# A change to a kernel

A Trainium2 kernel in raw Bass. Each change is traced through the code before it is run; then its result is given, and at the end why.

## The inputs

From the reference program:

~~~python
D_MODEL = 1024
BATCH = 1
SEQ = 1024
DEPTH = 1
CONV_WIDTH = D_MODEL
CONV_K = 3
N_Q_HEADS = 16
N_KV_HEADS = 4
HEAD_DIM = 64
ATTN_WIDTH = N_Q_HEADS * HEAD_DIM
KV_WIDTH = N_KV_HEADS * HEAD_DIM
WINDOW = 128
BLOCK = 128
N_BRANCHES = 2
EPS = 1e-6
NEG_INF = -1e30
IN_SIZES = (CONV_WIDTH, CONV_WIDTH, CONV_WIDTH, CONV_WIDTH,
            ATTN_WIDTH, KV_WIDTH, KV_WIDTH, ATTN_WIDTH,
            N_BRANCHES * D_MODEL)
IN_COLS = sum(IN_SIZES)
SPLIT_POINTS = tuple(int(c) for c in np.cumsum(IN_SIZES)[:-1])
N_MEM = 256
MIX_WIDTH = D_MODEL
POOL_WIDTH = MIX_WIDTH // 2
POOL_GROUPS = 4
POOL_GROUP_DIM = POOL_WIDTH // POOL_GROUPS
POOL_WINDOWS = (2, 4, 8, 16)
GLA_VALUE_WIDTH = MIX_WIDTH - POOL_WIDTH
GLA_KEY_WIDTH = GLA_VALUE_WIDTH // 2
GLA_HEADS = 4
GLA_DK = GLA_KEY_WIDTH // GLA_HEADS
GLA_DV = GLA_VALUE_WIDTH // GLA_HEADS
GLA_GATE_RANK = 16
GLA_GATE_NORMALIZER = 16.0
GLA_CHUNK = 64
OFF_Q = POOL_WIDTH
OFF_K = OFF_Q + GLA_KEY_WIDTH
XATTN_HEADS = 4
def setup_inputs(seed=0):
    out = dict(first_inputs(seed))
    for name, value in second_inputs(seed + 1).items():
        if name != "x":
            out[name + "_2"] = value
    return out
def setup_inputs(seed=0):
    import zlib
    import numpy as np
    out = dict(_drawn_inputs(seed))
    spreads = {}
    factors = {'q_norm_g': 8.0,
     'k_norm_g': 8.0,
     'sinks': 25.643,
     'gate_b': 8.0,
     'gk_b_2': 3.309,
     'gla_norm_w_2': 3.01,
     'norm_xattn_w_2': 8.0,
     'norm_mem_w_2': 7.201,
     'ffn_conv_b_2': 46.766,
     'norm_ffn_w_2': 8.0}
    for name, (base, spread) in spreads.items():
        noise = np.random.default_rng([zlib.crc32(name.encode()), seed]).standard_normal(out[name].shape)
        drawn = base * np.exp(spread * noise) if base else spread * noise
        out[name] = __import__('jax').numpy.asarray(drawn.astype(out[name].dtype))
    for name, factor in factors.items():
        out[name] = (out[name] * factor).astype(out[name].dtype)
    return out
~~~

## The kernel

This version passes the check below. Parts that the changes do not touch are left out, as marked.

~~~python
from contextlib import ExitStack
from itertools import accumulate
import concourse.bass as bass
from concourse import mybir
F32 = mybir.dt.float32
F32R = mybir.dt.float32r
U32 = mybir.dt.uint32
ALU = mybir.AluOpType
ACT = mybir.ActivationFunctionType
AX_X = mybir.AxisListType.X
P = 128
D = 1024
S = 1024
KT = D // P
HALF = 512
NB = S // P
# ... lines 17 to 20 left out
MEM = 256
# ... lines 22 to 25 left out
FF_TILES = FF // P
FF_GROUPS = (8, 8, 6)
# ... lines 28 to 51 left out
T_P = T_WO + 8
T_GL = T_P + 4
T_QK = T_GL + 1
T_V = T_QK + 4
T_R = T_V + 4
T_W2P = T_R + 4
T_WO2 = T_W2P + 8
T_XQ = T_WO2 + 8
# ... lines 60 to 67 left out
X_GROUPS = [(X_DENSE + _n, X_DENSE + _n + 1) for _n in range(16)]
T_XO = T_XQ + len(X_TILES)
T_FF = T_XO + 8
PLAIN = 3
T_DN = T_FF + 2 * PLAIN
T_LAST = T_DN + 8
# ... lines 74 to 80 stand in the diff
PCOL, _at = {}, 0
for _name, _n in PARAM_ROWS:
    PCOL[_name] = _at
    _at += _n
ROWS0 = _at
FFW = ROWS0
# ... lines 87 to 107 left out
def hybrid_then_mixer_kernel(nc, x, norm_g, w_in, conv_w, q_norm_g, k_norm_g, sinks, w_conv_out, w_attn_out,
# ... lines 109 to 113 left out
    with ctx:
# ... lines 115 to 121 left out
        A, B, C, DD, E = (base0 + n * BIG for n in range(5))
        WRING = base0 + 5 * BIG
# ... lines 124 to 131 left out
        whi = [at(f"whi{n}", [P, KT, P], F32R, WRING + (2 + n) * wbytes) for n in range(2)]
        wlo = [at(f"wlo{n}", [P, KT, P], F32R, WRING + (4 + n) * wbytes) for n in range(2)]
# ... lines 134 to 180 left out
        xraw = at("xraw", [P, NB, D], F32, C)
# ... lines 182 to 230 left out
        A, B, C, DD, E = C, DD, E, A, B
# ... lines 232 to 249 left out
        B, C = C, B
        resid = at("resid", [P, KT, S], F32, DD)
# ... lines 252 to 323 left out
        F_KEPT = [*range(8), *range(FF_TILES - FF_GROUPS[-1], FF_TILES)]
        fhi = {n: at(f"ffn_hi{n}", [P, S], F32R, f_at[n // 2] + 4096 * (n % 2)) for n in F_KEPT}
        flo = {n: at(f"ffn_lo{n}", [P, S], F32R, f_at[n // 2] + 8192 + 4096 * (n % 2)) for n in F_KEPT}
# ... lines 327 to 346 left out
        HB = NB // 2
        osq = at("out_square_sums", [P, NB, KT], F32, C + 8 * D)
        osum, oroot, oinv = (at(name, [P, NB], F32, C + 8 * D + 1024 + 32 * n)
# ... lines 350 to 355 left out
        def ps(n):
            return bank[n // 2][:, n % 2, :]
# ... lines 358 to 366 left out
        s_free = sem("acc_free")
# ... lines 368 to 428 left out
        s_fc = sem("out_copied")
        s_store = sem("out_stored")
# ... lines 431 to 496 left out
        s_out_normed = [sem(f"out_normed{n}") for n in range(2)]
        s_out_inverse = sem("out_inverse")
# ... lines 499 to 575 left out
        def _(sp):
# ... lines 577 to 581 left out
            def loads(t0, n, *srcs):
                m = len(srcs)
                with sp.Fori(0, n // m) as i:
                    for j, (w, c, step) in enumerate(srcs):
                        load(m * i + (t0 + j), (t0 + j) % 2, w[:, :, bass.ds(i * step + c, 1), :]
                             .rearrange("p k t n -> p k (t n)"))
# ... lines 588 to 660 left out
            loads(T_P, 4, (w2p, 0, 2), (w2p, 1, 2))
            load(T_GL, T_GL % 2, w2g[:, :, 0, :])
            loads(T_QK, 4, (w2q, 0, 2), (w2q, 1, 2))
            loads(T_V, 4, (w2v, 0, 2), (w2v, 1, 2))
            loads(T_R, 4, (w2r, 0, 2), (w2r, 1, 2))
            for t, w in ((T_W2P, tiles(w_out_2[0, 0:4 * P, :])), (T_WO2, tiles(w_out_2[0, 4 * P:8 * P, :]))):
                loads(t, 8, (w, 0, 2), (w, 1, 2))
            wq, wkv = tiles(xattn_wq_2[0]), tiles(xattn_wkv_2[0])
            for j in range(len(X_TILES) + KT):
                t = T_XQ + j
# ... lines 671 to 700 left out
            def next_pair(p, stored=None, last=False):
                sp.wait_ge(s_as, 4 * p + (AS0 + 4))
                sp.wait_ge(s_alo, 7 * p + (AHI0 + 3))
                if last:
                    load(T_DN, T_DN % 2, wd[:, :, 0, :])
                else:
                    load_gate(p + 1)
                if stored is not None and (not isinstance(p, int) or p):
                    store_f(stored)
                sp.wait_ge(s_alo, 7 * p + (AHI0 + 6))
                if last:
                    load(T_DN + 1, (T_DN + 1) % 2, wd[:, :, 1, :])
                else:
                    load_value(p + 1)
                if isinstance(p, int) and p == 0:
# ... lines 716 to 730 left out
            wd = tiles(ffn_w_down_2[0, 0:8 * P, :])
# ... lines 732 to 740 left out
            load(T_DN + 2, T_DN % 2, wd[:, :, 2, :])
            store_f(FF_TILES - 1)
            load(T_DN + 3, (T_DN + 1) % 2, wd[:, :, 3, :])
            loads(T_DN + 4, 4, (wd, 4, 2), (wd, 5, 2))
            wd1 = tiles(ffn_w_down_2[0, 8 * P:16 * P, :])
            wd = tiles(ffn_w_down_2[0, 16 * P:FF_TILES * P, :])
# ... lines 747 to 749 left out
            sp.wait_ge(s_wlo, T_LAST - 1)
            load_down(0, 0)
            sp.wait_ge(s_wlo, T_LAST)
            load_down(0, 1)
            for p in range(D_PAIRS):
# ... lines 755 to 758 left out
                else:
                    load(T_LAST, T_LAST % 2, wd[:, :, 0, :])
                sp.wait_ge(s_alo, DA0 + 7 * p + 6)
                if p < D_LAST:
                    load_down(p + 1, 1)
# ... lines 764 to 781 stand in the diff
            built.link(pool.memset(ident[:, :], 0.0))
            built.link(pool.affine_select(out=ident[:, :], in_=ident[:, :], compare_op=ALU.not_equal, fill=1.0,
                                          base=0, pattern=[[-1, P]], channel_multiplier=1))
            built.link(pool.memset(eps[:, :], EPS))
            built.link(pool.memset(ones[:, :], 1.0))
# ... lines 787 to 801 left out
            late = [(rows[0:4 * FF_TILES, 1, :], fw[0:4 * FF_TILES, :]),
                    (rows[0:2 * FF_TILES, 2, :], fw[4 * FF_TILES:6 * FF_TILES, :]),
                    (rows[2 * FF_TILES:4 * FF_TILES, 2, :], ffn_conv_b_2.rearrange("a (t n) -> (a t) n", n=P)),
                    (sink[:, :], sinks.broadcast_to([P, HEADS]))]
# ... lines 806 to 811 left out
            def sum_squares(n, f, buf):
                pool.wait_ge(s_sq, f + (8 * n + 1))
                if isinstance(f, int) and f == 0:
# ... lines 815 to 937 left out
            for n in range(4):
                if n:
                    pool.wait_ge(s_back, 16 * n)
                pool.dma_start(resid[:, 2 * n:2 * n + 2, :], spill_v[:, 2 * n:2 * n + 2, :]).then_inc(s_back, 16)
# ... lines 942 to 958 left out
            pool.wait_ge(s_acc, 2 * T_XQ)
# ... lines 960 to 1001 left out
            pool.wait_ge(s_acc, 2 * T_LAST)
# ... lines 1003 to 1009 left out
        def _(pe):
            def each(sem, base):
                return lambda k, h: None if h else (sem, base + k + 1)
            def dense(t, slot, hi, lo, k_tiles=KT, ready=None, free=None):
                pe.wait_ge(s_wlo, t + 1)
                for h in range(2):
                    pe.wait_ge(s_free, 2 * t + (h - 3 if free is None else free[h]))
                    acc = ps(2 * slot + h)
                    for k in range(k_tiles):
                        if ready is not None and ready(k, h) is not None:
                            pe.wait_ge(*ready(k, h))
                        xh, xl = hi[:, k, h * HALF:(h + 1) * HALF], lo[:, k, h * HALF:(h + 1) * HALF]
# ... lines 1022 to 1049 left out
            def turn_x(n):
                h, f = n // KT, n % KT
                pe.wait_ge(s_x[2 * h + f // 4], 16)
                acc = ring_bank(n)
# ... lines 1054 to 1056 left out
            def spread_r(h):
                acc = ring_bank(f"r{h}")
# ... lines 1059 to 1061 left out
            def key_step(t, n):
# ... lines 1063 to 1065 left out
                xh, xl = (x[:, k, h * HALF:(h + 1) * HALF] for x in (xhi, xlo))
# ... lines 1067 to 1169 left out
            def filler(first, end):
                for step in range(first, end):
# ... lines 1172 to 1176 left out
                    xh, xl = (x[:, k, h * HALF:(h + 1) * HALF] for x in (xhi, xlo))
# ... lines 1178 to 1210 left out
            def conv_product(a, b, to, p, q, inc=1):
# ... lines 1212 to 1220 left out
                for k in range(CHK):
                    if p == 0 and b == "t4":
                        pe.wait_ge(s_klo, FORM0 + 12 + k + 1)
                    xh, xl = cform_of(b, k)
# ... lines 1225 to 1255 left out
            def by_k(t, slot, hi, lo, order):
                pe.wait_ge(s_wlo, t + 1)
                pe.wait_ge(s_free, 2 * t - 2)
                for n, k in enumerate(order):
                    for h in range(2):
                        acc = ps(2 * slot + h)
                        xh, xl = hi[:, k, h * HALF:(h + 1) * HALF], lo[:, k, h * HALF:(h + 1) * HALF]
# ... lines 1263 to 1270 left out
            def y_product(a, b, to, p, q, inc=1):
# ... lines 1272 to 1278 left out
                for k in range(CHK):
                    if p == 0 and b in ("b11", "t4", "b22"):
                        pe.wait_ge(s_clo, {"b11": YB11, "t4": YT4, "b22": YB22}[b] + k + 1)
                    xh, xl = yfhi[b][:, k, :], yflo[b][:, k, :]
# ... lines 1283 to 1319 left out
            pe.wait_ge(s_wlo, T_GL + 1)
            for h in range(2):
                pe.wait_ge(s_free, 2 * T_GL + (h - 3))
# ... lines 1323 to 1354 left out
            def last_r_steps(h, steps):
                t, slot = T_W2P - 1, (T_W2P - 1) % 2
                for k in steps:
                    xh, xl = (x[:, k, h * HALF:(h + 1) * HALF] for x in (x2hi, x2lo))
# ... lines 1359 to 1362 left out
            def gla_turn(b):
# ... lines 1364 to 1366 left out
                if b >= 2:
                    pe.wait_ge(s_free, 2 * (T_W2P + b - 2) + 1)
# ... lines 1369 to 1422 left out
            def part(t, h, acc, hi, lo, sem, value, steps=range(4)):
                slot = t % 2
                pe.wait_ge(s_wlo, t + 1)
                for k in steps:
                    pe.wait_ge(sem, value if value else k + 1)
                    xh, xl = hi[:, k, h * HALF:(h + 1) * HALF], lo[:, k, h * HALF:(h + 1) * HALF]
# ... lines 1429 to 1437 left out
            pe.wait_ge(s_wlo, T_W2P)
            pe.wait_ge(s_free, 2 * T_W2P - 5)
            last_r_steps(0, range(KT)).then_inc(s_acc, 1)
            pe.wait_ge(s_gk_used, 8)
            pe.wait_ge(s_free, 2 * T_W2P - 2)
# ... lines 1443 to 1448 left out
            pe.wait_ge(s_free, 2 * T_W2P - 1)
            for b in range(NB):
# ... lines 1451 to 1456 left out
                if b == 2:
                    pe.wait_ge(s_free, 2 * T_W2P)
# ... lines 1459 to 1481 left out
            def mem_tile(t, slot):
                pe.wait_ge(s_wlo, t + 1)
                pe.wait_ge(s_free, 2 * t - 3)
                acc = ps(2 * slot)[:, 0:MEM]
# ... lines 1486 to 1490 left out
            def mem_v_out(t, slot, n):
                h = VO[n][0]
                pe.wait_ge(s_wlo, t + 1)
                pe.wait_ge(s_free, 2 * (T_XQ + X_TILES.index(("v", 2 * h + 1)) + 1))
# ... lines 1495 to 1529 left out
            def x_scores(u):
                h, j = u // 4, u % 4
                if j == 0:
                    for kind in ("q", "k"):
                        pe.wait_ge(s_free, 2 * (T_XQ + X_TILES.index((kind, 2 * h + 1)) + 1))
# ... lines 1535 to 1554 left out
            def first_out(h):
# ... lines 1556 to 1558 left out
                for k in range(KT):
                    if k == 6:
                        pe.wait_ge(s_x_pt_lo, 14 + 2 * h)
                    xh, xl = xphi[:, k, h * HALF:(h + 1) * HALF], xplo[:, k, h * HALF:(h + 1) * HALF]
# ... lines 1563 to 1586 left out
            def form_product(a, b, to, p, q, inc=1):
# ... lines 1588 to 1593 left out
                for k in range(HK):
                    if first and b == "t4":
                        pe.wait_ge(s_xlo, 36 + k + 1)
                    xh, xl = form_of(b, k)
# ... lines 1598 to 1626 left out
            def down_tile(t, slot, n0):
                pe.wait_ge(s_wlo, t + 1)
                for h in range(2):
                    pe.wait_ge(s_free, 2 * t + (h - 3))
                    for k in range(8):
                        pe.wait_ge(s_ffn_lo, n0 + k + 1)
                        xh, xl = fhi[n0 + k][:, h * HALF:(h + 1) * HALF], flo[n0 + k][:, h * HALF:(h + 1) * HALF]
                        pe.matmul(ps(2 * slot + h), whi[slot][:, k, :], xh, start=(k == 0), stop=False)
                        pe.matmul(ps(2 * slot + h), whi[slot][:, k, :], xl, start=False, stop=False)
                        last = pe.matmul(ps(2 * slot + h), wlo[slot][:, k, :], xh, start=False, stop=(k == 7))
                    last.then_inc(s_acc, 1)
            def first_down_tile():
                slot = T_DN % 2
                pe.wait_ge(s_wlo, T_DN + 1)
                for ks in (range(0, 6), range(6, 8)):
                    for h in range(2):
                        for k in ks:
                            pe.wait_ge(s_ffn_lo, k + 1)
                            xh, xl = fhi[k][:, h * HALF:(h + 1) * HALF], flo[k][:, h * HALF:(h + 1) * HALF]
                            pe.matmul(ps(2 * slot + h), whi[slot][:, k, :], xh, start=(k == 0), stop=False)
                            pe.matmul(ps(2 * slot + h), whi[slot][:, k, :], xl, start=False, stop=False)
                            last = pe.matmul(ps(2 * slot + h), wlo[slot][:, k, :], xh, start=False, stop=(k == 7))
# ... lines 1649 to 1654 left out
            def last_down_tile():
                t, slot = T_LAST - 1, (T_LAST - 1) % 2
                pe.wait_ge(s_wlo, t + 1)
                pe.wait_ge(s_free, 2 * t - 2)
                for k in range(8):
                    for h in range(2):
                        xh, xl = fhi[k][:, h * HALF:(h + 1) * HALF], flo[k][:, h * HALF:(h + 1) * HALF]
                        pe.matmul(ps(2 * slot + h), whi[slot][:, k, :], xh, start=(k == 0), stop=False)
                        pe.matmul(ps(2 * slot + h), whi[slot][:, k, :], xl, start=False, stop=False)
                        last = pe.matmul(ps(2 * slot + h), wlo[slot][:, k, :], xh, start=False, stop=(k == 7))
# ... lines 1665 to 1669 left out
            def down_product(a, b, to, p, q, inc=1):
# ... lines 1671 to 1673 left out
                if p == 0 and to == "x":
                    pe.wait_ge(s_free, 2 * T_LAST - 2)
                if p == 1 and to == "x":
                    pe.wait_ge(s_free, 2 * T_LAST)
                for k in range(CHK):
                    if p == 0 and b in ("b11", "t4", "b22"):
                        pe.wait_ge(s_clo, {"b11": DB11, "t4": DT4, "b22": DB22}[b] + k + 1)
                    xh, xl = dfhi[b][:, k, :], dflo[b][:, k, :]
                    pe.matmul(o, dahi[a][:, k, :], xh, start=(k == 0 and not onto), stop=False, skip_group_check=True)
                    pe.matmul(o, dahi[a][:, k, :], xl, start=False, stop=False, skip_group_check=True)
# ... lines 1684 to 1700 left out
                pe.wait_ge(s_cp, DCP + 3 * p + 3)
                down_product("a22", "t4", "y", p, q, 2 if last else 1)
                pe.wait_ge(s_c, DC + 5 * p + 1)
                down_product("s4", "b22", "z", p, q)
            down_product("a11", "b11", "x", 0, 0)
# ... lines 1706 to 1735 stand in the diff
                    pe.wait_ge(s_c, DC + 5 * (D_LAST - 1 + n) + 4)
# ... lines 1737 to 1743 stand in the diff
                pairs = (C_PAIRS if t >= T_YB else 0) + (Y_PAIRS if t >= T_WO else 0) + (FORM_PAIRS if t >= T_DN else 0) \
                    + (D_PAIRS if t >= T_LAST else 0)
# ... lines 1746 to 1752 stand in the diff
                act.wait_ge(s_w[slot], i * (8 * m) + 16 * (t0 // 2 + 1 + C_PAIRS + Y_PAIRS))
                act.wait_ge(s_acc, i * (2 * m) + 2 * (t0 - 1))
                act.activation(whi[slot][:, :, :], wraw[slot][:, :, :], ACT.Copy).then_inc(s_whi, 1)
            def root(n):
                act.wait_ge(s_sum, 8 * (n + 1))
                act.activation(sphi[:, :], ssum[:, :], ACT.Copy).then_inc(s_ssp, 1)
                for h in range(2):
                    act.wait_ge(s_ms, 2 * n + h + 1)
                    act.activation(ps(4 + h), ps(4 + h), ACT.Sqrt, bias=eps[:, 0:1], scale=1.0 / D)\
# ... lines 1762 to 1781 left out
            def x_square(b):
# ... lines 1783 to 1786 left out
                act.activation(sq[0][:, :], xraw[:, b, :], ACT.Square, accum_out=xss[:, b:b + 1]).then_inc(s_sq, 1)
            for n in range(2 * KT):
                h, f = n // KT, n % KT
                half = slice(h * HALF, (h + 1) * HALF)
                acc = ps(4 + ring.index(n) % 4)
                g = PCOL["norm_g"] + f
                act.wait_ge(s_xt, n + 1)
                last = act.activation(xhi[:, f, half], acc, ACT.Copy, scale=pcol[:, g:g + 1])
                if n % 2 and n < KT:
                    last = act.activation(xt32[:, f, half], acc, ACT.Copy)
# ... lines 1797 to 1801 left out
                if n == KT + 3 or n == 2 * KT - 1:
                    b = n - KT - 3
                    act.wait_ge(s_sq, b + 4)
                    act.activation(xroot[:, b:b + 4], xss[:, b:b + 4], ACT.Sqrt, bias=eps[:, 0:1],
                                   scale=1.0 / D).then_inc(s_rs, 1)
            act.wait_ge(s_acc, 3)
            split(2, 0)
            for t in range(2):
                act.wait_ge(s_free, 3 + t)
                act.activation(rk[t][:, :], kraw[:, t, :], ACT.Square).then_inc(s_ksq, 1)
# ... lines 1812 to 1819 left out
            def q_square(n, h):
# ... lines 1821 to 1824 left out
                act.activation(qsq[n % 2][:, h * HALF:(h + 1) * HALF], ps(2 * (t % 2) + h), ACT.Square)\
# ... lines 1826 to 1843 left out
            def query_root(i):
                act.wait_ge(s_qvar, i + 1)
                part = rq[:, :, i, :, :].rearrange("p b h s -> p b (h s)")
                act.activation(part, part, ACT.Sqrt, bias=eps[:, 0:1], scale=1.0 / DH).then_inc(s_qrs, 1)
# ... lines 1848 to 1851 left out
            zeros = ident[:, :].rearrange("p (a n) -> p a n", a=1).broadcast_to([P, KV, P])
            for t in range(2, T_F):
# ... lines 1854 to 1860 left out
                if t == 2:
                    for n in range(4):
                        act.wait_ge(s_kms, n + 1)
                        act.activation(rk[n // 2][:, (n % 2) * HALF:(n % 2 + 1) * HALF], ps(4 + n), ACT.Sqrt,
                                       bias=eps[:, 0:1], scale=1.0 / DH).then_inc(s_krs, 1)
# ... lines 1866 to 1893 left out
            def exps(u, par):
                act.wait_ge(s_neg, u + 1)
                for hh in range(4):
                    act.activation(Sx[par][:, hh, :], Sx[par][:, hh, :], ACT.Exp, bias=nm[par][:, hh:hh + 1],
                                   accum_out=sums[par][:, hh:hh + 1])
# ... lines 1899 to 1984 left out
            def conv_tap(b):
# ... lines 1986 to 1991 left out
                act.activation(tv[:, :], cu2[:, 0, 0:S], ACT.Copy, scale=pcol[:, c:c + 1]).then_inc(s_tap0, 1)
# ... lines 1993 to 2084 left out
            def gate_tanh(n):
# ... lines 2086 to 2088 left out
                act.activation(g, g, ACT.Tanh, scale=0.5, bias=hgb[:, c:c + 1]).then_inc(s_gt, 1)
# ... lines 2090 to 2205 left out
            def residual(n, t0, hi, g):
                with act.Fori(0, 4) as i:
                    for j in range(2):
# ... lines 2209 to 2211 left out
                        act.activation(hi[:, bass.ds(f, 1), :], resid[:, bass.ds(f, 1), :], ACT.Copy,
                                       scale=pcol[:, bass.ds(f + g, 1)]).then_inc(s_xhi, 1)
                        hold(act, s_sum, f + (8 * n - 1))
                        act.activation(sq[j][:, :].rearrange("p (a n) -> p a n", a=1), resid[:, bass.ds(f, 1), :],
                                       ACT.Square).then_inc(s_sq, 1)
# ... lines 2217 to 2222 left out
            act.wait_ge(s_free, 2 * (T_GL + 1))
# ... lines 2224 to 2231 left out
            def gate_exps(m):
# ... lines 2233 to 2236 left out
                for h in range(2):
# ... lines 2238 to 2241 left out
                    act.activation(ghalf[:, :], gsum[:, half], ACT.Exp, scale=1.0 / 16).then_inc(s_gk_exp, 1)
                    act.wait_ge(s_gk_used, n + 1)
                    act.activation(ghalf[:, :], gsum[:, half], ACT.Exp, scale=-1.0 / 16)
                    act.activation(gk[:, m, half], gk[:, m, half], ACT.Exp, scale=1.0 / 16).then_inc(s_gk_exp, 1)
# ... lines 2246 to 2283 left out
            def gla_root(b):
# ... lines 2285 to 2287 left out
                act.activation(groot[:, :], bank[2][:, 0, 2 * P:2 * P + 4], ACT.Sqrt, bias=eps[:, 0:1],
                               scale=1.0 / P).then_inc(s_gla_o_root, 1)
# ... lines 2290 to 2317 left out
            for h in range(4):
                last = act.activation(gdlo[:, h, :], ident[:, :], ACT.Copy, scale=ginvlo[:, h:h + 1])
# ... lines 2320 to 2323 left out
            for f in range(KT):
# ... lines 2325 to 2327 left out
                act.dma_start(spill_v[:, f, :], resid[:, f, :]).then_inc(s_x3_stored, 16)
                act.activation(x3hi[:, f, :], resid[:, f, :], ACT.Copy, scale=pcol[:, c:c + 1]).then_inc(s_xhi, 1)
                act.wait_ge(s_sum, f + 15)
                act.activation(sq[f % 2][:, :], resid[:, f, :], ACT.Square).then_inc(s_sq, 1)
            def x_q_hi(j, h):
                t, n = T_XQ + j, X_TILES[j][1]
                act.wait_ge(s_acc, 2 * t + h + 1)
                act.activation(xqhi[:, n, h * HALF:(h + 1) * HALF], ps(2 * (t % 2) + h), ACT.Copy).then_inc(s_xq_hi, 1)
            def x_tile(j):
                kind, n = X_TILES[j]
                t, slot = T_XQ + j, (T_XQ + j) % 2
# ... lines 2339 to 2361 left out
            for a in range(2):
                act.activation(R[:, :], mraw[:, a, :], ACT.Square, accum_out=stats[:, a:a + 1])\
                    .then_inc(s_mem_squared, 1)
                act.wait_ge(s_mem_squared, a + 1)
            act.activation(stats[:, 2:4], stats[:, 0:2], ACT.Sqrt, bias=eps[:, 0:1], scale=1.0 / D)\
                .then_inc(s_mem_squared, 1)
            split(T_XQ + 2, T_XQ % 2)
            x_q_hi(0, 1)
            act.wait_ge(s_ms, 6)
            act.activation(xroot3[:, :], ps(4)[:, 0:NB], ACT.Sqrt, bias=eps[:, 0:1], scale=1.0 / D).then_inc(s_rs, 2)
            act.wait_ge(s_mem_inverse, 2)
            for a in range(2):
                act.activation(mraw[:, a, :], mraw[:, a, :], ACT.Copy, scale=stats[:, 4 + a:5 + a])\
                    .then_inc(s_mem_scaled, 1)
            x_tile(1)
            for c in range(4):
                act.wait_ge(s_mem_turned, c + 1)
                for f in range(2 * c, 2 * c + 2):
                    last = act.activation(mthi[:, f, :], ps(4 + c)[:, (f % 2) * MEM:(f % 2 + 1) * MEM], ACT.Copy,
                                          scale=pcol[:, PCOL["norm_mem_w_2"] + f:PCOL["norm_mem_w_2"] + f + 1])
# ... lines 2382 to 2385 left out
            def x_exps(u):
# ... lines 2387 to 2390 left out
                for a in range(2):
                    b = 2 * j + a
                    last = act.activation(xsx[j % 2][:, a, :], ps(4 + j % 2)[:, a * MEM:(a + 1) * MEM], ACT.Exp,
                                          bias=nm[j % 2][:, a:a + 1], scale=xpos[:, b:b + 1],
                                          accum_out=sums[j % 2][:, a:a + 1])
# ... lines 2396 to 2403 left out
            def x3_back(h):
                if h:
                    act.wait_ge(s_x3_back, 16 * h)
                act.dma_start(resid[:, 2 * h:2 * h + 2, :], spill_v[:, 2 * h:2 * h + 2, :]).then_inc(s_x3_back, 16)
# ... lines 2408 to 2418 left out
            x_exps(4 * XHEADS - 1)
            x3_back(XHEADS - 1)
            x_turned_hi(4 * XHEADS - 2)
            split(T_XO + 1, (T_XO + 1) % 2)
            x_turned_hi(4 * XHEADS - 1)
# ... lines 2424 to 2445 stand in the diff
                first = isinstance(p, int) and p == 0
                src = {"a11": wraw[G0][:, 0:HK, :], "a12": wraw[G0][:, HK:KT, :], "a22": wraw[G1][:, HK:KT, :]}.get(name)
                if src is None:
                    ready = {"s1": 1, "s2": 2, "s4": 3, "s3": 4}
                    act.wait_ge(s_as, 4 * p + (AS0 + ready[name]))
# ... lines 2451 to 2465 left out
                elif name == "a11":
                    act.wait_ge(s_m, M0 + 1 if isinstance(p, int) and p == 1 else 7 * p + (M0 - 8))
# ... lines 2468 to 2473 left out
            def form_term(k, h):
                if k:
                    act.wait_ge(s_braw, BRAW0 + 4 * k - (0 if h else 3))
                act.activation(bx[h][:, :], resid[:, k, h * HALF:(h + 1) * HALF], ACT.Copy, scale=gain(k))\
# ... lines 2478 to 2488 left out
            def tap0(n, u, dst, c):
                if n is not None and (not isinstance(n, int) or n):
# ... lines 2491 to 2494 left out
                act.activation(dst[:, :], u[:, 0:S], ACT.Identity, bias=pcol[:, cut(n + (c + FFW + 6 * FF_TILES), 1)],
                               scale=pcol[:, cut(n + (c + FFW), 1)]).then_inc(s_tap0, 1)
# ... lines 2497 to 2520 left out
            def y_begin(p, q):
                act.wait_ge(s_m, M0 + 1 if isinstance(p, int) and p == 0 else 7 * p + (M0 - 1))
                if not isinstance(p, int) or p >= 2:
                    act.wait_ge(s_c, 4 * p + (R0 - 6))
                act.activation(ps(FORM_BANKS[q]["y"]), ps(FORM_BANKS[q]["x"]), ACT.Copy).then_inc(s_cp, 1)
            def copy_v(p, q, last=False):
                act.wait_ge(s_m, 7 * p + (M0 + (2 if last else 3)))
                if not isinstance(p, int) or p:
                    act.wait_ge(s_c, 4 * p + (R0 - 1))
                act.activation(vb[:, :], ps(FORM_BANKS[q]["y"]), ACT.Copy).then_inc(s_cp, 1)
            def copy_u3(p, q, last=False):
                act.wait_ge(s_m, 7 * p + (M0 + (4 if last else 5)))
                act.wait_ge(s_tap, 2 * p + (TAP0 + 2 * PLAIN - (0 if isinstance(p, int) and p == 0 else 1)))
                act.activation(uv[:, 2 + HALF:2 + S], ps(FORM_BANKS[q]["y"]), ACT.Copy).then_inc(s_cp, 1)
            def f_hi(n):
                o = n if n < 8 else n - N_LAST + 8
                act.wait_ge(s_x[o % 4], 16 * (o // 4 + 2))
                act.activation(fhi[n][:, :], fraw[n][:, :], ACT.Copy).then_inc(s_ffn_hi, 1)
# ... lines 2539 to 2612 left out
            def down_weight_hi(name, p):
# ... lines 2614 to 2621 left out
                if p == 0:
                    if name == "a11":
                        act.wait_ge(s_conv_stored, DST + 16 * CHK)
                    if name == "a12":
                        act.wait_ge(s_acc, 2 * T_LAST)
# ... lines 2627 to 2635 left out
            def down_y_begin(p, q):
                act.wait_ge(s_m, DM + (7 * p - 1 if p else 1))
                if p == 1:
                    act.wait_ge(s_free, 2 * T_LAST)
# ... lines 2640 to 2673 left out
            def down_step(p, q):
                down_weight_hi("s4", p)
                if p == D_LAST:
# ... lines 2677 to 2683 left out
                    split(T_LAST, T_LAST % 2)
# ... lines 2685 to 2687 left out
                    split(T_LAST + 1, (T_LAST + 1) % 2)
# ... lines 2689 to 2698 left out
                down_weight_hi("s1", p + 1)
                down_weight_hi("a12", p + 1)
                down_weight_hi("s2", p + 1)
                down_copy_u3(p, q)
                down_weight_hi("s3", p + 1)
                down_y_begin(p + 1, 1 - q)
# ... lines 2705 to 2712 stand in the diff
                if n == KT + 1:
                    result_root(0)
                if n == KT + 2:
# ... lines 2716 to 2725 stand in the diff
            def split(t, slot):
                dve.wait_ge(s_whi, t + 1)
                n = 4 if isinstance(t, int) and T_W2P <= t < T_XQ else KT
                if isinstance(t, int) and t == T_GL:
                    dve.tensor_tensor(whi[slot][:, :, 16:32], wraw[slot][:, :, 0:16],
                                      whi[slot][:, :, 0:16].bitcast(F32), ALU.subtract).then_inc(s_wlo, 1)
                    return
                dve.tensor_tensor(wlo[slot][:, 0:n, :], wraw[slot][:, 0:n, :], whi[slot][:, 0:n, :].bitcast(F32),
                                  ALU.subtract).then_inc(s_wlo, 1)
            def evac(t, h, slot, dst, parts=(0, P), bank_at=None):
                dve.wait_ge(s_acc, 2 * t + (h + 1))
                lo, hi = parts
                acc = ps(2 * slot + h if bank_at is None else bank_at)
                ins = dve.tensor_tensor(dst, acc[lo:hi, :], R[lo:hi, h * HALF:(h + 1) * HALF], ALU.mult)
# ... lines 2740 to 2754 left out
            def first_lower(n):
                h, f = n // KT, n % KT
                half = slice(h * HALF, (h + 1) * HALF)
                acc = ps(4 + ring.index(n) % 4)
                g = PCOL["norm_g"] + f
                dve.wait_ge(s_xh0, n + 1)
                dve.scalar_tensor_tensor(out=xlo[:, f, half], in0=acc, scalar=pcol[:, g:g + 1],
                                         in1=xhi[:, f, half].bitcast(F32), op0=ALU.mult, op1=ALU.subtract)\
                    .then_inc(s_xl0, 1)
                if n % 2 == 0 or n >= KT:
                    dve.tensor_copy(xt32[:, f, half], acc).then_inc(s_xc, 1)
            def first_diag(h):
                dve.wait_ge(s_rs, h + 1)
                blocks = slice(4 * h, 4 * h + 4)
                order.link(dve.reciprocal(xinv[:, blocks], xroot[:, blocks]))
                dve.tensor_tensor(xdiag[:, h, :, :], ident[:, :].rearrange("p (a n) -> p a n", a=1)
                                  .broadcast_to([P, 4, P]), xinv[:, blocks].rearrange("p (b a) -> p b a", a=1)
                                  .broadcast_to([P, 4, P]), ALU.mult).then_inc(s_sum, 4)
# ... lines 2773 to 2830 left out
            def query_var(i):
                dve.wait_ge(s_qsum_t, i + 1)
                sums_i = ps(SUM_BANKS[i])[:, 0:NB * 8].rearrange("p (b s h) -> p b h s", b=NB, s=2)
                for s in range(2):
                    last = dve.tensor_tensor(rq[:, :, i, :, s], sums_i[:, :, :, s],
                                             xinv2[:, :].rearrange("p (b a) -> p b a", a=1).broadcast_to([P, NB, 4]),
                                             ALU.mult)
                last.then_inc(s_qvar, 1)
            def query_inverse(i):
                dve.wait_ge(s_qrs, i + 1)
                part = rq[:, :, i, :, :].rearrange("p b h s -> p b (h s)")
                order.link(dve.reciprocal(part, part))
                order.link(dve.tensor_scalar(part, part, float(DH) ** -0.5, None, ALU.mult))
            def value_lo(c):
                dve.wait_ge(s_v, c + 1)
                blocks = vst[:, 1 + 2 * c:3 + 2 * c, :, :]
                dve.tensor_tensor(blocks[:, :, :, DH:P], ps(V_BANKS[c]).rearrange("p (b g n) -> p b g n", b=2, g=KV),
                                  blocks[:, :, :, 0:DH].bitcast(F32), ALU.subtract).then_inc(s_vlo, 1)
# ... lines 2849 to 3404 left out
            for h in range(2):
                evac(T_GL, h, T_GL % 2, glow[:, h * HALF:(h + 1) * HALF], (0, 32)).then_inc(s_free, 1)
# ... lines 3407 to 3480 left out
            evac(T_W2P - 1, 0, (T_W2P - 1) % 2, r32[:, 3, 0:HALF]).then_inc(s_free, 1)
# ... lines 3482 to 3506 left out
            def gla_diag(b):
# ... lines 3508 to 3523 left out
                dve.tensor_tensor(gdlo[:, :, :], eye, ginvlo[:, :].rearrange("p (h a) -> p h a", a=1)
                                  .broadcast_to([P, 4, P]), ALU.mult).then_inc(s_gla_diag, 1)
# ... lines 3526 to 3543 left out
            def add_result(t, f, h, acc):
                dve.wait_ge(s_acc, 2 * t + (h + 1))
                r = resid[:, f, h * HALF:(h + 1) * HALF]
                dve.tensor_tensor(r, acc, r, ALU.add).then_inc(s_free, 1)
# ... lines 3548 to 3550 left out
            evac(T_W2P - 1, 1, (T_W2P - 1) % 2, r32[:, 3, HALF:S]).then_inc(s_free, 1)
# ... lines 3552 to 3907 left out
            def down_weight_sum(name, p):
# ... lines 3909 to 3911 left out
                if name == "s1":
# ... lines 3913 to 3915 left out
                    else:
                        dve.wait_ge(s_acc, 2 * (T_LAST - 1))
                    ins = dve.tensor_tensor(to, a21, a22, ALU.add)
                if name == "s2":
# ... lines 3920 to 3922 left out
                    else:
                        dve.wait_ge(s_acc, 2 * T_LAST)
# ... lines 3925 to 3948 left out
            def z_add(p, q):
                dve.wait_ge(s_m, DM + 7 * p + (3 if p == D_LAST else 2))
                r = resid[:, 2 * p + 1, HALF:S]
                dve.tensor_tensor(r, ps(DBANKS[q]["z"]), r, ALU.add).then_inc(s_c, 1)
            def v_add(p):
                dve.wait_ge(s_cp, DCP + 3 * p + 2)
                r = resid[:, 2 * p, HALF:S]
                dve.tensor_tensor(r, vb[:, :], r, ALU.add).then_inc(s_c, 1)
            def u_add(p):
                dve.wait_ge(s_cp, DCP + 3 * p + 3)
                dve.wait_ge(s_c, DC + 5 * p + 1)
                r = resid[:, 2 * p + 1, HALF:S]
                dve.tensor_tensor(r, du3[:, :], r, ALU.add).then_inc(s_c, 1)
            def xy_add(p, q):
                dve.wait_ge(s_m, DM + 7 * p + 7)
                r = resid[:, 2 * p:2 * p + 2, 0:HALF]
                dve.tensor_tensor(r, bank[DBANKS[q]["x"] // 2][:, :, :], r, ALU.add).then_inc(s_c, 1)
            def z_last(p, q):
                dve.wait_ge(s_m, DM + 7 * p + 8)
                dve.wait_ge(s_c, DC + 5 * p + 4)
                r = resid[:, 2 * p, HALF:S]
# ... lines 3970 to 3991 left out
            def down_step(p, q):
# ... lines 3993 to 3995 left out
                if p == D_LAST:
# ... lines 3997 to 3999 left out
                    split(T_LAST, T_LAST % 2)
                    f_lo(N_LAST + 2)
                    f_lo(N_LAST + 3)
                    split(T_LAST + 1, (T_LAST + 1) % 2)
# ... lines 4004 to 4022 left out
                down_weight_lo("s2", p + 1)
                down_weight_lo("s3", p + 1)
                xy_add(p, q)
                down_weight_lo("a22", p + 1)
            for p in range(D_PAIRS):
# ... lines 4028 to 4045 stand in the diff
                dve.wait_ge(s_fc, KT * (h + 1))
            def result_norm(b, part=slice(0, D)):
# ... lines 4048 to 4065 stand in the diff
                if n == KT:
                    result_sum(0)
                if n == KT + 1:
                    result_inverse(0)
# ... lines 4070 to 4081 stand in the diff
        'norm_xattn_w_2', 'norm_mem_w_2', 'xattn_wq_2', 'xattn_wkv_2', 'xattn_wo_2', 'norm_ffn_w_2', 'ffn_w_up_2',
        'ffn_conv_w_2', 'ffn_conv_b_2', 'ffn_w_down_2', 'norm_final_w_2']
_OUTS = [((1, 1024, 1024), 'float32')]
def kernel(**inputs):
    import numpy as _np
# ... lines 4087 to 4101 left out
~~~

## The check

Each version is built for the chip and then run in the instruction-level simulator with its race detector on. The run must end, and the outputs must be finite and agree with the reference within bounds. A version can fail by a data race, a semaphore race, a deadlock, NaN or inf, wrong values, a read of memory that it has not written, or a refusal by the build. The simulator fills memory that was never written with NaN and refuses most reads of bytes that still belong to an earlier tile.

## Change 1, to the kernel above

~~~diff
--- before.py
+++ after.py
@@ -74,7 +74,9 @@
 D_PAIRS = KT // 2
 FORM_PAIRS = FF_TILES - PLAIN
 WEIGHT_ORDER = ("a11", "s1", "a12", "s2", "s3", "a22", "s4")
-T_END = T_LAST + 16
+PASSES = ((0, 4), (4, 2), (6, 2))
+PARTS = KT * len(PASSES)
+T_END = T_LAST + PARTS
 PARAM_ROWS = [("norm_g", 8), ("conv_w", 24), ("gate_b", 16), ("norm_mix_w_2", 8), ("pool_scale_2", 4),
               ("gk_b_2", 2), ("gla_norm_w_2", 1), ("norm_xattn_w_2", 8), ("norm_mem_w_2", 8),
               ("norm_ffn_w_2", 8)]
@@ -764,18 +766,18 @@
                 else:
                     load(T_LAST + 1, (T_LAST + 1) % 2, wd[:, :, 1, :])
             loads(T_LAST + 2, 6, (wd, 2, 2), (wd, 3, 2))
-            loads(T_LAST + 8, 8, (wd, 0, 2), (wd, 1, 2))
+            for n in range(1, len(PASSES)):
+                loads(T_LAST + KT * n, KT, (wd, 0, 2), (wd, 1, 2))
             out_v = out[0].rearrange("(b p) d -> p b d", p=P)
-            for b in range(NB):
-                if b == HB:
-                    for n in range(2):
-                        part = slice(n * HALF, (n + 1) * HALF)
-                        sp.wait_ge(s_out_normed[0], 3 + n)
-                        sp.dma_start(out_v[:, b, part], y[:, b, part]).then_inc(s_store, 16)
-                else:
-                    sp.wait_ge(s_out_normed[b % 2], 5 if b == 6 else b // 2 + 1)
-                    sp.dma_start(out_v[:, b, :], y[:, b, :]).then_inc(s_store, 16)
-            sp.wait_ge(s_store, 16 * (NB + 1))
+            for b in range(NB - 2):
+                sp.wait_ge(s_out_normed[b % 2], b // 2 + 1)
+                sp.dma_start(out_v[:, b, :], y[:, b, :]).then_inc(s_store, 16)
+            for n in range(2):
+                part = slice(n * HALF, (n + 1) * HALF)
+                for b in range(NB - 2, NB):
+                    sp.wait_ge(s_out_normed[b % 2], HB + n)
+                    sp.dma_start(out_v[:, b, part], y[:, b, part]).then_inc(s_store, 16)
+            sp.wait_ge(s_store, 16 * (NB + 2))
         @block.gpsimd
         def _(pool):
             built = Tally(pool, s_const)
@@ -1706,30 +1708,30 @@
             for p in range(D_PAIRS):
                 down_step(p, p % 2)
             def turn_result(n):
-                h, f = n // KT, n % KT
-                pe.wait_ge(s_free, 2 * (T_LAST + n) + (1 if n == 2 * KT - 1 else 2))
+                (b0, blocks), f = PASSES[n // KT], n % KT
+                pe.wait_ge(s_free, 2 * (T_LAST + n) + (1 if n == PARTS - 1 else 2))
                 if n >= 4:
                     pe.wait_ge(s_fc, n - 3)
-                for j in range(HB):
-                    b = HB * h + j
-                    if n == 2 * KT - 1 and j == 2:
+                for j in range(blocks):
+                    b = b0 + j
+                    if n == PARTS - 1 and j == 1:
                         pe.wait_ge(s_free, 2 * (T_LAST + n) + 2)
                     last = pe.transpose(ps(4 + n % 4)[:, j * P:(j + 1) * P], resid[:, f, b * P:(b + 1) * P],
                                         ident[:, :])
                 last.then_inc(s_ft, 1)
             def last_steps(n):
-                t, h, slot = T_LAST + n, n // KT, (T_LAST + n) % 2
+                (b0, blocks), slot = PASSES[n // KT], (T_LAST + n) % 2
+                acc, tokens = ps(2 * slot + n // KT % 2)[:, 0:blocks * P], slice(b0 * P, (b0 + blocks) * P)
                 for k in range(FF_GROUPS[-1]):
                     m = FF_TILES - FF_GROUPS[-1] + k
                     if n % KT == 0:
                         pe.wait_ge(s_ffn_lo, 8 + k + 1)
-                    xh, xl = fhi[m][:, h * HALF:(h + 1) * HALF], flo[m][:, h * HALF:(h + 1) * HALF]
-                    pe.matmul(ps(2 * slot + h), whi[slot][:, k, :], xh, start=(k == 0), stop=False)
-                    pe.matmul(ps(2 * slot + h), whi[slot][:, k, :], xl, start=False, stop=False)
-                    last = pe.matmul(ps(2 * slot + h), wlo[slot][:, k, :], xh, start=False,
-                                     stop=(k == FF_GROUPS[-1] - 1))
+                    xh, xl = fhi[m][:, tokens], flo[m][:, tokens]
+                    pe.matmul(acc, whi[slot][:, k, :], xh, start=(k == 0), stop=False)
+                    pe.matmul(acc, whi[slot][:, k, :], xl, start=False, stop=False)
+                    last = pe.matmul(acc, wlo[slot][:, k, :], xh, start=False, stop=(k == FF_GROUPS[-1] - 1))
                 last.then_inc(s_acc, 2)
-            for n in range(2 * KT):
+            for n in range(PARTS):
                 pe.wait_ge(s_wlo, T_LAST + n + 1)
                 pe.wait_ge(s_free, 2 * (T_LAST + n) - 2)
                 if n < 2:
@@ -1737,7 +1739,7 @@
                 last_steps(n)
                 if n:
                     turn_result(n - 1)
-            turn_result(2 * KT - 1)
+            turn_result(PARTS - 1)
         @block.scalar
         def _(act):
             def split(t, slot):
@@ -1746,7 +1748,7 @@
                 act.wait_ge(s_w[slot], 16 * (t // 2 + 1 + pairs))
                 if t >= 2:
                     act.wait_ge(s_acc, 2 * (t - 1))
-                n, m = 4 if T_W2P <= t < T_XQ else KT, 16 if t == T_GL else P
+                n, m = 4 if T_W2P <= t < T_XQ else FF_GROUPS[-1] if t >= T_LAST else KT, 16 if t == T_GL else P
                 act.activation(whi[slot][:, 0:n, 0:m], wraw[slot][:, 0:n, 0:m], ACT.Copy).then_inc(s_whi, 1)
             def split_at(i, m, t0):
                 slot = t0 % 2
@@ -2424,22 +2426,23 @@
             act.wait_ge(s_vo_stored[1], VO0 + 128)
             residual(3, T_XO, x4hi, PCOL["norm_ffn_w_2"])
             def square_result(n):
-                h, f = n // KT, n % KT
+                (b0, blocks), f = PASSES[n // KT], n % KT
                 act.wait_ge(s_ft, n + 1)
                 if n >= 2:
                     act.wait_ge(s_out_squared, n - 1)
-                for j in range(HB):
+                for j in range(blocks):
                     last = act.activation(ojunk[:, HB * (n % 2) + j, :], ps(4 + n % 4)[:, j * P:(j + 1) * P],
-                                          ACT.Square, accum_out=osq[:, HB * h + j, f:f + 1])
+                                          ACT.Square, accum_out=osq[:, b0 + j, f:f + 1])
                 last.then_inc(s_out_squared, 1)
             def result_root(h):
-                blocks = slice(HB * h, HB * h + HB)
+                blocks = slice(PASSES[h][0], sum(PASSES[h]))
                 act.wait_ge(s_out_summed, h + 1)
                 act.activation(oroot[:, blocks], osum[:, blocks], ACT.Sqrt, bias=eps[:, 0:1], scale=1.0 / D)\
                     .then_inc(s_krs, 1)
-            def result_norm(b):
-                act.wait_ge(s_out_inverse, b // HB + 1)
-                act.activation(y[:, b, :], y[:, b, :], ACT.Copy, scale=oinv[:, b:b + 1]).then_inc(s_out_normed[1], 1)
+            def result_norm(b, part=slice(0, D)):
+                act.wait_ge(s_out_inverse, 1 if b < HB else b // 2)
+                act.activation(y[:, b, part], y[:, b, part], ACT.Copy, scale=oinv[:, b:b + 1])\
+                    .then_inc(s_out_normed[1], 1)
             root(3)
             def weight_hi(name, p, free=None):
                 n = WEIGHT_ORDER.index(name)
@@ -2705,8 +2708,8 @@
                 down_weight_hi("a22", p + 1)
             for p in range(D_PAIRS):
                 down_step(p, p % 2)
-            for n in range(2 * KT):
-                if n + 2 < 2 * KT:
+            for n in range(PARTS):
+                if n + 2 < PARTS:
                     split(T_LAST + n + 2, (T_LAST + n) % 2)
                 if n:
                     square_result(n - 1)
@@ -2716,10 +2719,14 @@
                     result_norm(1)
                 if n == KT + 3:
                     result_norm(3)
-            square_result(2 * KT - 1)
-            result_root(1)
-            result_norm(5)
-            result_norm(7)
+                if n == 2 * KT + 1:
+                    result_root(1)
+                if n == 2 * KT + 2:
+                    result_norm(5)
+            square_result(PARTS - 1)
+            result_root(2)
+            result_norm(7, slice(0, HALF))
+            result_norm(7, slice(HALF, D))
         @block.vector
         def _(dve):
             order = Tally(dve, s_dve)
@@ -4028,18 +4035,18 @@
                 down_step(p, p % 2)
             z_last(D_LAST, D_LAST % 2)
             def scale_result(n):
-                h, f = n // KT, n % KT
+                (b0, blocks), f = PASSES[n // KT], n % KT
                 dve.wait_ge(s_out_squared, n + 1)
-                dve.tensor_tensor(y[:, HB * h:HB * h + HB, f * P:(f + 1) * P],
-                                  ps(4 + n % 4).rearrange("p (b n) -> p b n", b=HB),
+                dve.tensor_tensor(y[:, b0:b0 + blocks, f * P:(f + 1) * P],
+                                  ps(4 + n % 4)[:, 0:blocks * P].rearrange("p (b n) -> p b n", b=blocks),
                                   gfin[:, f * P:(f + 1) * P].rearrange("p (a n) -> p a n", a=1)
-                                  .broadcast_to([P, HB, P]), ALU.mult).then_inc(s_fc, 1)
+                                  .broadcast_to([P, blocks, P]), ALU.mult).then_inc(s_fc, 1)
             def result_sum(h):
-                blocks = slice(HB * h, HB * h + HB)
+                blocks = slice(PASSES[h][0], sum(PASSES[h]))
                 dve.wait_ge(s_out_squared, KT * (h + 1))
                 dve.tensor_reduce(osum[:, blocks], osq[:, blocks, :], AX_X, ALU.add).then_inc(s_out_summed, 1)
             def result_inverse(h):
-                blocks = slice(HB * h, HB * h + HB)
+                blocks = slice(PASSES[h][0], sum(PASSES[h]))
                 dve.wait_ge(s_krs, h + 5)
                 dve.reciprocal(oinv[:, blocks], oroot[:, blocks]).then_inc(s_out_inverse, 1)
                 dve.wait_ge(s_out_inverse, h + 1)
@@ -4048,18 +4055,18 @@
                 dve.tensor_scalar(y[:, b, part], y[:, b, part], oinv[:, b:b + 1], None, ALU.mult)\
                     .then_inc(s_out_normed[0], 1)
             dve.wait_ge(s_gk_loaded, 80)
-            for n in range(2 * KT):
-                h, f = n // KT, n % KT
+            for n in range(PARTS):
+                (b0, blocks), f = PASSES[n // KT], n % KT
                 tt, sl = T_LAST + n, (T_LAST + n) % 2
                 dve.wait_ge(s_acc, 2 * tt + 2)
-                r = resid[:, f, h * HALF:(h + 1) * HALF]
-                if n < 2 * KT - 1:
-                    dve.tensor_tensor(r, ps(2 * sl + h), r, ALU.add).then_inc(s_free, 2)
+                r = resid[:, f, b0 * P:(b0 + blocks) * P]
+                acc = ps(2 * sl + n // KT % 2)
+                if n < PARTS - 1:
+                    dve.tensor_tensor(r, acc[:, 0:blocks * P], r, ALU.add).then_inc(s_free, 2)
                 else:
-                    for part in (slice(0, 2 * P), slice(2 * P, HALF)):
-                        dve.tensor_tensor(r[:, part], ps(2 * sl + h)[:, part], r[:, part], ALU.add)\
-                            .then_inc(s_free, 1)
-                if n + 2 < 2 * KT:
+                    for part in (slice(0, P), slice(P, 2 * P)):
+                        dve.tensor_tensor(r[:, part], acc[:, part], r[:, part], ALU.add).then_inc(s_free, 1)
+                if n + 2 < PARTS:
                     split(tt + 2, sl)
                 if n:
                     scale_result(n - 1)
@@ -4070,12 +4077,16 @@
                     result_norm(0)
                 if n == KT + 2:
                     result_norm(2)
-            result_sum(1)
-            scale_result(2 * KT - 1)
-            result_inverse(1)
-            result_norm(4, slice(0, HALF))
-            result_norm(4, slice(HALF, D))
-            result_norm(6)
+                if n == 2 * KT:
+                    result_sum(1)
+                if n == 2 * KT + 1:
+                    result_inverse(1)
+                    result_norm(4)
+            result_sum(2)
+            scale_result(PARTS - 1)
+            result_inverse(2)
+            result_norm(6, slice(0, HALF))
+            result_norm(6, slice(HALF, D))
 N_PAR, N_PAR2 = len(PARAM_ROWS), 3 + 1 + 4
 _INS = ['x', 'norm_g', 'w_in', 'conv_w', 'q_norm_g', 'k_norm_g', 'sinks', 'w_conv_out', 'w_attn_out', 'gate_b', 'w_out',
         'mem_2', 'norm_mix_w_2', 'w_in_2', 'pool_w_2', 'pool_scale_2', 'gk_w2_2', 'gk_b_2', 'gla_norm_w_2', 'w_out_2',
~~~

### Trace

1. The diff in order.
- Constants: `PASSES = ((0, 4), (4, 2), (6, 2))`, `PARTS` = 24, `T_END` = `T_LAST` + 24.
- Sync queue: two extra groups of eight loads; the stores become 6 full blocks plus 4 halves, on `s_out_normed`, `s_store`.
- Tensor: `turn_result` and `last_steps` take a pass's blocks, on banks ps(0..3) and ps(4..7), `s_free`, `s_fc`, `s_ft`, `s_acc`, `s_ffn_lo`.
- Scalar: `split` copies 6 k-tiles for `t >= T_LAST`; squares, roots and norms follow passes, on `osq`, `osum`, `oroot`, `y`, `s_krs`, `s_out_normed[1]`.
- Vector: evacuation, scaling, sums, inverses and norms follow passes, on `resid`, `y`, `oinv`, `s_free`, `s_fc`, `s_out_inverse`, `s_out_normed[0]`.

2. Weight loads. `load(T_LAST)`, `load(T_LAST + 1)` and `loads(T_LAST + 2, 6, (wd, 2, 2), (wd, 3, 2))` cover n = 0..7. The loop with n = 1, 2 covers 8..15 and 16..23, columns 0..7 each time. The slot is (t0 + j) % 2, and t0 moves by 8, so parity holds. `split` waits for `16 * (t // 2 + 1 + pairs)`; two more tiles mean one more load per slot, and `pairs` is constant from `T_LAST` on. The body of `load` is left out; its per-tile form takes t as before.

3. The shortened copy. Scalar writes `whi[slot][:, 0:6, :]`, but the Vector `split` has `n = ... else KT`, so it reads `wraw` and `whi` at 0:8. Does it read unwritten or racing bytes at `whi[...][6:8]`? Those bytes were filled by the splits of tiles up to `T_LAST - 1`, possibly followed by down-product operands in the ring, whose placement is left out. Formerly Scalar wrote 6:8 at this same queue position, so each earlier writer had to be ordered before it. Vector still waits `s_whi, t + 1` from that position, so it inherits that ordering. Afterwards no printed line writes `whi` 6:8 again. The difference lands in `wlo` 6:8. `last_steps` reads k in `range(FF_GROUPS[-1])`, 0..5 only, so no stale value reaches a product. The raw 6:8 tiles were read in this phase before as well. The suspicion closes on those k bounds and the `s_whi` wait.

4. Accumulator banks. acc is `ps(2 * slot + n // KT % 2)`: the second half is 0 for n = 0..7, 1 for 8..15, 0 for 16..23. Vector uses the same expression with `sl`. PE part n waits `s_free >= 2*(T_LAST+n) - 2`, so part n-2 is evacuated. Part n-1 may be under evacuation, but it sits in the other slot, hence another bank. At n = 16 the previous part, 15, is in the other slot. Each group begins with `start=(k == 0)` and is alone in its bank. The Trainium skill (PSUM page) says the first matmul clears the bits of the whole bank on its quadrants; nothing else is open there. The output is 256 fp32 columns, under 512, and SBUF slices at multiples of 512 bytes are aligned.

5. Token ranges. `tokens` is 0:512, 512:768, 768:1024, and `resid[:, f, b0*P:(b0+blocks)*P]` matches. Together they cover 1024 columns once. `s_ffn_lo` is checked at n = 0, 8, 16, already met after the first.

6. Transposes. `turn_result(n)` waits `s_free >= 2*(T_LAST+n)+2`. For n = 23 it is +1, then +2 at j == 1. Vector's last part adds columns 0:P, then P:2P, one increment each, giving 2*T_LAST+47 and +48. Block 6 is turned after the first and block 7 after the second, so both match. Bank 4 + n % 4 is reused after `s_fc >= n - 3`, meaning scale n-4 is done, and that scale waited for its square. At n = 23 the wait is 20.

7. Squares. `osq[:, b0 + j, f:f+1]` fills blocks 0..3, 4..5, 6..7. `ojunk` at `HB*(n%2)+j` is guarded by `s_out_squared >= n-1`. `result_sum(h)` waits 8, 16, 24 and reads its own blocks. Sum 1 at Vector n = 16 follows `scale_result(15)`, while Scalar may write squares for blocks 6, 7: disjoint bytes.

8. Can the middle root deadlock? Scalar at n = 17 issues split of part 19 (needs `s_acc` after part 17), square 16 (needs `s_ft` 17), then root 1, which needs `s_out_summed` 2. Vector gives that at n = 16, whose scale 15 needs square 15 from Scalar n = 16. PE part 17 needs `wlo` of part 17, made by Vector at n = 15. PE turn 16 follows part 17 and needs evacuation 16 and `s_fc` 13. Vector at n = 17 evacuates, splits part 19 after Scalar's copy, scales 16, then `result_inverse(1)` waits `s_krs` 6, which Scalar n = 17 supplies. Scalar's next item, at n = 18, is split 20, which needs PE part 18. Its weights came at Vector n = 16. No cycle.

9. The tail. Vector's sum 2 needs 24 squares. Square 23 needs turn 23, which needs Vector's evacuation 23 and `s_fc` 20, both earlier on Vector. Root 2 makes `s_krs` 7 = 2 + 5, as h = 0, 1, 2 wait for 5, 6, 7. `result_inverse` then waits `s_fc` 24, given by scale 23 before it.

10. Norms. Inverse 1 comes after scale 16, so the wait `s_fc >= 16` holds and block 4, written by parts 8..15, is whole. Scalar's wait is `1 if b < HB else b // 2`: block 5 waits 2, block 7 waits 3. Does block 7 see scale 23 finished? Scale 23 precedes the reciprocal that raises `s_out_inverse` to 3 on Vector. The Trainium skill (VectorE page) says the next operation does not start until the pipe empties, with a warning about visibility to a reader that has no semaphore. Here the reader waits on the later instruction's completion increment, and the TensorE page calls the VectorE queue strict FIFO.

11. Stores. `s_out_normed[0]`: blocks 0, 2, 4 give 1, 2, 3 and block 6's halves 4, 5. `s_out_normed[1]`: blocks 1, 3, 5 give 1, 2, 3 and block 7's halves 4, 5. Sync waits `b // 2 + 1` = 1, 1, 2, 2, 3, 3, then HB = 4 and 5. Ten DMAs give 160 = 16 * (8 + 2). Every block is stored once, and its store follows its norm.

12. Lifetimes. `y[4:8]` was already written while PE read `fhi` columns 512:1024 and `resid`. Parts 8..23 read only those columns, and `y[0:4]` is written only in the first pass. No buffer grows. Other users of `T_END`, if any, are left out.

13. Weighing. No certain or schedule-dependent fault appears. The riskiest access is Vector's read of `whi` 6:8 that Scalar no longer refreshes; it is closed by `dve.wait_ge(s_whi, t + 1)` and by PE's use of only k = 0..5. The forecast is a pass.

Verdict before the run: it passes the check (chance of passing: 88 in 100).

### Result

The version read memory that it had not written, or went out of bounds.

~~~text
RuntimeError: Attempt to read data for sbuf tensor whi1_52 (id: 10) accessed memory that's potentially conflicting with
  - d_s1_lo_358 (line 131, 
~~~

## Trying a fix

The message says that a read of `whi1_52` meets bytes that may belong to `d_s1_lo_358`; it places that name at line 131 and is cut after it. Step 3 raised this read but closed it wrongly. The changed Scalar `split` writes only `whi[slot][:, 0:6, :]` for `t >= T_LAST`, because `FF_GROUPS[-1]` is 6. The Vector `split` still has `else KT`, so it reads `whi[slot][:, 0:8, :]`. Likely `d_s1_lo`, a down-product operand, covers k-tiles 6:8 of `whi[1]` and was written later; the full copy used to take those bytes back. The `s_whi` wait gives order, not contents. A repair must bound the subtraction by what Scalar writes. Restoring the full copy would undo the shortening, while `last_steps` uses only k = 0..5. Both slots share the mended line.

~~~diff
--- before.py
+++ after.py
@@ -2733,5 +2733,6 @@
             def split(t, slot):
                 dve.wait_ge(s_whi, t + 1)
-                n = 4 if isinstance(t, int) and T_W2P <= t < T_XQ else KT
+                n = 4 if isinstance(t, int) and T_W2P <= t < T_XQ else \
+                    FF_GROUPS[-1] if isinstance(t, int) and t >= T_LAST else KT
                 if isinstance(t, int) and t == T_GL:
                     dve.tensor_tensor(whi[slot][:, :, 16:32], wraw[slot][:, :, 0:16],
~~~

For every tile from `T_LAST` on, both engines now handle k-tiles 0:6, so the subtraction reads only fresh `whi` bytes, and `last_steps` reads nothing beyond them. The `isinstance` test keeps loop expressions on `KT`. Semaphore counts and tile sizes stay as they were. The remaining risk is a second fault in the passes or the tail that the early stop hid; the trace of those counts makes a pass likely. Chance of passing: 88 in 100.

The patched version passed the check.

The run confirms that narrowing the Vector subtraction ends the refused read and that parts, counts and tail pass; the patched version was not run on a chip. The patch cures the fault: the stray read is gone, no wait is added and the shortened Scalar copy stays. It gives up no overlap. That `d_s1_lo` covers k-tiles 6:8 of `whi[1]` was a guess at left-out lines, marked as likely; the run does not settle the layout.

## Why change 1 failed

The rule that decides the case comes from the stated check: most reads of bytes that still belong to an earlier tile are refused, however well ordered and whether or not the result is used. Before the change Scalar rewrote k-tiles 6 and 7 of `whi` for each weight tile from `T_LAST` on, and so took those bytes back before the Vector `tensor_tensor` read them.

On a chip the stray difference lands in `wlo[slot][:, 6:8, :]`, which `last_steps` never reads, and the old code wrote that same range at that point. By the printed code the results would be unharmed; not run.

The trace in hindsight. Step 3 found the exact place and asked the right question, then closed it wrongly. It said "Vector still waits `s_whi, t + 1` from that position, so it inherits that ordering" and that no stale value reaches a product. Both claims answer a race or wrong values, not a question of whose bytes are read.

Step 3 even said "possibly followed by down-product operands in the ring", which is precisely the refused case. The printed code pointed there: `down_weight_hi("s1", p + 1)` stands in the same `down_step` as `split(T_LAST, T_LAST % 2)`. The step did not ask under which name the bytes were last written. Step 13 ranked this access as the riskiest, yet repeated the closure and forecast a pass. The patched version leaves the order and the product bounds as they were and narrows only the Vector subtraction, that is its two reads and its write to `wlo`.

Three smaller statements of the trace were also wrong, without bearing on the failure. Step 1 counts two extra groups of eight loads, but one of the two was there before. Step 4 gives every output 256 columns; in the first pass it has 512, which still fills just one bank. Step 12 says that `y[0:4]` is written only in the first pass, but `result_norm` writes those blocks during the second.

To carry over. When a change narrows the range one engine writes into a buffer whose space other tensors reuse, check every reader, on any engine: for most reads, it must narrow too, or the bytes it still reads must have been last written under the name it reads. An ordered read with an unused result still fails this check, as most reads do, if the bytes belong to another tensor.
